# A change to a kernel

A Trainium2 kernel in Tile. Each change is traced through the code before it is run; then its result is given, and at the end why.

## The inputs

From the reference program:

~~~python
D_MODEL = 1024
BATCH = 1
SEQ = 256
DEPTH = 2
D_MIX = D_MODEL
ATT_HEADS = 8
ATT_HEAD_DIM = 64
ATT_WIDTH = ATT_HEADS * ATT_HEAD_DIM
MLSTM_HEADS = 4
MLSTM_HEAD_DIM = 128
MLSTM_WIDTH = MLSTM_HEADS * MLSTM_HEAD_DIM
Q_RANK = 256
N_IDX_HEADS = 8
IDX_DIM = 64
INDEX_TOPK = 256
Q_BLOCK = 128
MLSTM_CHUNK = 64
CONV_WIDTH = 4
FFN_HIDDEN = -(-8 * D_MODEL // (3 * 256)) * 256
ROPE_THETA = 10000.0
EPS = 1e-6
IN_SPLITS = (Q_RANK, ATT_WIDTH, ATT_WIDTH, IDX_DIM, N_IDX_HEADS,
             MLSTM_WIDTH, MLSTM_WIDTH, MLSTM_WIDTH, MLSTM_WIDTH, MLSTM_HEADS, MLSTM_HEADS)
IN_COLS = sum(IN_SPLITS)
kernel_name = "hybrid_dsa_mlstm_sandwich_adaln_block"
_drawn_inputs = setup_inputs
def setup_inputs(seed: int = 0) -> dict:
    key = jax.random.key(seed)
    ks = jax.random.split(key, 24)
    L = DEPTH
    def nrm(k, shape, scale):
        return jax.random.normal(k, shape, jnp.float32) * scale
    def gain(k, shape):
        return 1.0 + 0.05 * jax.random.normal(k, shape, jnp.float32)
    x = nrm(ks[0], (BATCH, SEQ, D_MODEL), 1.0)
    c = nrm(ks[1], (BATCH, D_MODEL), 1.0)
    offsets = jax.random.randint(ks[2], (BATCH, 1), 0, 1024, dtype=jnp.int32)
    positions = (offsets + jnp.arange(SEQ, dtype=jnp.int32)[None, :]).astype(jnp.int32)
    b_fgate = (jnp.linspace(3.0, 6.0, MLSTM_HEADS, dtype=jnp.float32)[None, :]
               + nrm(ks[14], (L, MLSTM_HEADS), 0.1))
    return {
        "x": x,
        "c": c,
        "positions": positions,
        "w_mod": nrm(ks[3], (L, D_MODEL, 6 * D_MODEL), 0.5 * D_MODEL ** -0.5),
        "b_mod": nrm(ks[4], (L, 6 * D_MODEL), 0.01),
        "mix_norm_pre": gain(ks[5], (L, D_MODEL)),
        "mix_norm_post": gain(ks[6], (L, D_MODEL)),
        "w_in": nrm(ks[7], (L, D_MODEL, IN_COLS), D_MODEL ** -0.5),
        "q_latent_norm": gain(ks[8], (L, Q_RANK)),
        "w_q_up": nrm(ks[9], (L, Q_RANK, ATT_WIDTH), Q_RANK ** -0.5),
        "w_qidx_up": nrm(ks[10], (L, Q_RANK, N_IDX_HEADS * IDX_DIM), Q_RANK ** -0.5),
        "conv_w": nrm(ks[11], (L, CONV_WIDTH, 2 * MLSTM_WIDTH), CONV_WIDTH ** -0.5),
        "conv_b": nrm(ks[12], (L, 2 * MLSTM_WIDTH), 0.01),
        "b_igate": nrm(ks[13], (L, MLSTM_HEADS), 0.1),
        "b_fgate": b_fgate,
        "attn_out_norm": gain(ks[15], (L, ATT_WIDTH)),
        "mlstm_out_norm": gain(ks[16], (L, MLSTM_WIDTH)),
        "w_out": nrm(ks[17], (L, D_MIX, D_MODEL), D_MIX ** -0.5),
        "ffn_norm_pre": gain(ks[18], (L, D_MODEL)),
        "ffn_norm_post": gain(ks[19], (L, D_MODEL)),
        "w_gate_up": nrm(ks[20], (L, D_MODEL, 2 * FFN_HIDDEN), D_MODEL ** -0.5),
        "w_down": nrm(ks[21], (L, FFN_HIDDEN, D_MODEL), FFN_HIDDEN ** -0.5),
    }
def setup_inputs(seed=0):
    import zlib
    import numpy as np
    out = dict(_drawn_inputs(seed))
    spreads = {}
    factors = {'conv_b': 24.535,
     'b_igate': 64.0,
     'mlstm_out_norm': 10.975,
     'q_latent_norm': 3.847,
     'attn_out_norm': 5.737,
     'ffn_norm_post': 2.756}
    for name, (base, spread) in spreads.items():
        noise = np.random.default_rng([zlib.crc32(name.encode()), seed]).standard_normal(out[name].shape)
        drawn = base * np.exp(spread * noise) if base else spread * noise
        out[name] = __import__('jax').numpy.asarray(drawn.astype(out[name].dtype))
    for name, factor in factors.items():
        out[name] = (out[name] * factor).astype(out[name].dtype)
    return out
~~~

## The kernel

This version passes the check below. Parts that the changes do not touch are left out, as marked.

~~~python
import math
from contextlib import ExitStack
import numpy as np
import concourse.bass as bass
import concourse.tile as tile
from concourse import mybir
from concourse.masks import make_identity
from concourse._compat import with_exitstack
F32 = mybir.dt.float32
F32R = mybir.dt.float32r
BF16 = mybir.dt.bfloat16
I32 = mybir.dt.int32
AF = mybir.ActivationFunctionType
ALU = mybir.AluOpType
AX = mybir.AxisListType
P = 128
S = 256
NT = S // P
D = 1024
KD = D // P
L = 2
AH, AD = 8, 64
MH, MD = 4, 128
RANK = 256
FFN = 2816
# ... lines 26 to 28 left out
C_CQ, C_KA, C_VA, C_KI = 0, 256, 768, 1280
C_QM, C_KM, C_VM, C_OM, C_IF = 1352, 1864, 2376, 2888, 3400
MASKED = -3.3e38
# ... lines 32 to 39 left out
HEADS = ((0, 2, 4, 6, 1, 3, 5, 7), (0, 2, 1, 3, 4, 6, 5, 7))
SH_M, SC_M, G_M, SH_F, SC_F, G_F = range(6)
ROW_OF = {SC_M: ("Ar", "mix_pre", 1.0), SC_F: ("Ar", "ffn_pre", 1.0), G_M: ("gB", "mix_post", 0.0),
          G_F: ("gB", "ffn_post", 0.0)}
def r3(ap, a):
    return ap.rearrange("p (a b) -> p a b", a=a)
@with_exitstack
def tile_hybrid_decoder(ctx: ExitStack, tc: tile.TileContext, a, out):
    nc = tc.nc
    const = ctx.enter_context(tc.tile_pool(name="const", bufs=1))
    ring = ctx.enter_context(tc.tile_pool(name="ring", bufs=6))
    split = ctx.enter_context(tc.tile_pool(name="split", bufs=5))
    keep = ctx.enter_context(tc.tile_pool(name="keep", bufs=1))
    work = ctx.enter_context(tc.tile_pool(name="work", bufs=2))
    small = ctx.enter_context(tc.tile_pool(name="small", bufs=2))
    psA = ctx.enter_context(tc.tile_pool(name="psA", bufs=4, space=bass.MemoryType.PSUM))
    psB = ctx.enter_context(tc.tile_pool(name="psB", bufs=4, space=bass.MemoryType.PSUM))
    def bankA(name):
        return psA.tile([P, 512], F32, tag="A", name=name)
    def bankB(name):
        return psB.tile([P, 512], F32, tag="B", name=name)
    def t2k(name, dt=F32, n=512):
        return work.tile([P, n], dt, tag="t2k", name=name, bufs=8)
    def load(src, view, name):
        raw = ring.tile([P, 2048], F32, tag="raw", name=name)
# ... lines 65 to 74 stand in the diff
        return hv, lv
    def load_cols(w, c0, name):
        return load(w[:, c0:c0 + 256].rearrange("(k p) n -> p k n", p=P), lambda t: r3(t, 8), name)
    def load_rows(w, r, name):
        return load(w[r * 256:(r + 1) * 256, :].rearrange("(k p) n -> p k n", p=P), lambda t: r3(t, 2), name)
    def mm3(ps, lt, rt, first, last):
        nc.tensor.matmul(ps, lt[0], rt[0], start=first, stop=False)
        nc.tensor.matmul(ps, lt[0], rt[1], start=False, stop=False)
        nc.tensor.matmul(ps, lt[1], rt[0], start=False, stop=last)
# ... lines 84 to 86 left out
    ident = const.tile([P, P], F32, tag="ident", name="ident")
# ... lines 88 to 90 left out
    ones = const.tile([P, 1], F32, tag="ones", name="ones")
    nc.gpsimd.memset(ones, 1.0)
    one4 = ones[:MH, 0:1].to_broadcast([MH, S])
    nc.scalar.activation(crow, crow, AF.Silu)
    pc = bankB("pc")
# ... lines 96 to 124 stand in the diff
        w = load(a["w_mod"][l][c * 256:(c + 1) * 256, b * D:(b + 1) * D].rearrange("(k p) n -> p k n", p=P),
                 lambda t: r3(t, 2), f"wm{l}{b}{c}")
        for kk in range(2):
            k = 2 * c + kk
            if aside:
                o = acc if k == 0 else w[:, kk, :]
                nc.scalar.activation(o, w[:, kk, :], AF.Copy, scale=ccol[:, k:k + 1])
                for n in range(0, D if k else 0, 512):
                    nc.gpsimd.tensor_tensor(acc[:, n:n + 512], acc[:, n:n + 512], o[:, n:n + 512], op=ALU.add)
            elif k == 0:
                nc.vector.tensor_scalar_mul(acc, w[:, kk, :], ccol[:, k:k + 1])
            else:
                nc.vector.scalar_tensor_tensor(acc, w[:, kk, :], ccol[:, k:k + 1], acc, op0=ALU.mult, op1=ALU.add)
        if c == 3:
# ... lines 139 to 150 stand in the diff
        t = small.tile([P, 8], F32, tag=f"A{b}", name=f"A{l}{b}")
        nc.vector.scalar_tensor_tensor(t, mod_of(l, b), add, vec[l][norm], op0=ALU.add, op1=ALU.mult)
        return t
    def as_row(col, tag, nm):
        g = keep.tile([P, D], F32, tag=tag, name=nm)
# ... lines 156 to 167 left out
    def row_rms(halves, nm, between=()):
# ... lines 169 to 176 left out
    def xhalf(i, n):
        return x[:, i, n * 512:(n + 1) * 512]
# ... lines 179 to 186 left out
        return tuple(keep.tile([P, KD, S], F32R, tag=t, name=nm + t) for t in ("hh", "hl"))
    def first_norm(nm):
        xT = [work.tile([P, 4, S], F32, tag="big", name=f"{nm}xT{g}", bufs=3) for g in range(2)]
        for i in range(NT):
            r = row_rms([xhalf(i, 0), xhalf(i, 1)], f"{nm}x{i}")
            for g in range(2):
                xr = t2k(f"{nm}xr{i}{g}")
                nc.vector.tensor_scalar_mul(xr, xhalf(i, g), r)
                ps = bankB(f"{nm}pt{i}{g}")
                for j in range(4):
# ... lines 197 to 229 stand in the diff
        nc.scalar.copy(xs, src)
        pr = bankB(nm + "p")
        nc.tensor.matmul(pr, perm, xs, start=True, stop=True)
        cb = cosT[:, None, :].to_broadcast([P, 2, S])
        sb = sinT[:, None, :].to_broadcast([P, 2, S])
        nc.gpsimd.tensor_tensor(dst, r3(xs, 2), cb, op=ALU.mult)
        b = t2k(nm + "b")
        nc.vector.tensor_mul(r3(b, 2), r3(pr, 2), sb)
# ... lines 238 to 270 stand in the diff
        nc.sync.dma_start(rv[:, :, 72:80], win[:, C_IF:C_IF + 8].rearrange("(k p) n -> p k n", p=P))
        hi, lo = split_half(rv, nm + "wsm")
        ps = bankB(nm + "pki")
        for k in range(KD):
            mm3(ps[:80, :S], (hi[:, k, :], lo[:, k, :]), (h[0][:, k, :], h[1][:, k, :]), k == 0, k == KD - 1)
# ... lines 276 to 283 stand in the diff
        kidx = keep.tile([P, 1, S], F32, tag="kidx", name=nm + "kidx")
        rb = t2k(nm + "kib")
        nc.vector.tensor_mul(kidx[:, 0, :], pr[:, 0:S], cosT)
        nc.vector.tensor_mul(rb[:, :S], pr[:, S:], sinT)
        nc.vector.tensor_add(kidx[:, 0, :], kidx[:, 0, :], rb[:, :S])
        wif = small.tile([P, NT, 16], F32, tag="wif", name=nm + "wif")
        pw = bankB(nm + "pwif")
# ... lines 291 to 305 stand in the diff
        nc.sync.dma_start(rv[:, 1], a["w_q_up"][l].rearrange("(k p) n -> p k n", p=P))
        qT = {}
        for which, name in ((0, "qidx"), (1, "q")):
            qT[name] = keep.tile([P, 4, S], F32, tag=name, name=nm + name)
            uh, ul = split_half(rv[:, which], f"{nm}wup{which}")
# ... lines 311 to 317 left out
            if which == 0:
# ... lines 319 to 323 left out
                rq = small.tile([P, NT], F32, tag="rqm", name=nm + "rqm")
                nc.vector.tensor_scalar(rq, pq[:, 0:NT], EPS, None, op0=ALU.add)
                rq = rsqrt(rq, nm + "rq")
                rs = small.tile([P, NT], F32, tag="rs", name=nm + "rs")
                nc.vector.tensor_scalar(rs, rq, AD ** -0.5, None, op0=ALU.mult)
                wi = small.tile([P, NT, 8], F32, tag="wi", name=nm + "wi")
# ... lines 330 to 335 stand in the diff
            per = 512 // w_
            sc = work.tile([P, S], F32, tag="score", name=f"{nm}sc{i}")
            for h0 in range(0, 8, per):
                ps = bankA(f"{nm}pi{i}{h0}")
                for g in range(per):
                    hd = HEADS[i][h0 + g]
                    b = 64 * (hd % 2)
                    nc.tensor.matmul(ps[:, g * w_:(g + 1) * w_], qT["qidx"][b:b + 64, hd // 2, i * P:(i + 1) * P],
                                     kidx[b:b + 64, 0, :w_], start=True, stop=True)
                rl = t2k(f"{nm}rl{i}{h0}")
                nc.scalar.activation(rl, ps, AF.Relu)
                for g in range(per):
                    hd = HEADS[i][h0 + g]
# ... lines 349 to 353 left out
            nc.gpsimd.affine_select(out=sc[:, i * P:w_], in_=sc[:, i * P:w_], pattern=[[-1, P]], compare_op=ALU.is_ge,
                                    fill=MASKED, base=0, channel_multiplier=1)
            for t in range(NSEL // 8):
                m8 = small.tile([P, 8], F32, tag="m8", name=f"{nm}m8{i}{t}")
                nc.vector.max(out=m8, in_=sc[:, :w_])
                nc.vector.match_replace(out=sc[:, :w_], in_to_replace=m8, in_values=sc[:, :w_], imm_value=TAKEN)
            mk = keep.tile([P, w_], F32, tag=f"mask{i}", name=f"{nm}mk{i}")
            nc.vector.tensor_scalar(mk, sc[:, :w_], 0.5 * (MASKED + TAKEN), OFF, op0=ALU.is_gt, op1=ALU.mult)
# ... lines 362 to 405 stand in the diff
            for j in range(4):
                nc.tensor.transpose(ps[:, j * P:(j + 1) * P], src[:, j * P:(j + 1) * P], ident)
            tk = slice(i * P, (i + 1) * P)
            for j in range(4):
                nc.scalar.activation(cath[:, j0 + j, tk], ps[:, j * P:(j + 1) * P], AF.Identity, scale=gain[:, j:j + 1])
# ... lines 411 to 413 left out
        for i in range(NT):
# ... lines 415 to 418 left out
            for h0 in range(0, 8, 2 * per):
                lm = work.tile([P, 2 * per, w_], F32, tag="big", name=f"{nm}lm{i}{h0}", bufs=3)
                for g0 in range(0, 2 * per, per):
                    ps = bankA(f"{nm}pl{i}{h0}{g0}")
                    for g in range(per):
                        hd = HEADS[i][h0 + g0 + g]
# ... lines 425 to 431 left out
                for g in range(2 * per):
                    hd = HEADS[i][h0 + g]
                    nc.scalar.activation(lm[:, g, :], lm[:, g, :], AF.Exp, bias=mx[:, g:g + 1], accum_out=den[:, hd:hd + 1])
                for g0 in range(0, 2 * per, per):
                    pt = bankA(f"{nm}pT{i}{h0}{g0}")
# ... lines 437 to 442 left out
                    for g in range(per):
                        hd = HEADS[i][h0 + g0 + g]
# ... lines 445 to 454 left out
            nc.vector.tensor_mul(sa, sa, rd)
            nc.vector.tensor_mul(sa, sa, rd)
            nc.vector.tensor_scalar(sa, sa, EPS, None, op0=ALU.add)
            ra = rsqrt(sa, f"{nm}ra{i}")
            nc.vector.tensor_mul(rd, rd, ra)
# ... lines 460 to 521 stand in the diff
            d = small.tile([P, MH], F32, tag="md", name=f"{nm}md{i}")
            nv = numS[:, i, :, MD]
            nc.vector.scalar_tensor_tensor(d, nv, -1.0, nv, op0=ALU.mult, op1=ALU.max)
            nc.vector.tensor_tensor(d, d, uc[:, 1, i, :], op=ALU.max)
            nc.vector.reciprocal(d, d)
            sm = small.tile([P, MH], F32, tag="sm", name=f"{nm}sm{i}")
# ... lines 528 to 534 left out
            mo = t2k(f"{nm}mo{i}")
            for hd in range(MH):
                c = slice(hd * MD, (hd + 1) * MD)
                nc.vector.scalar_tensor_tensor(mo[:, c], numS[:, i, hd, 0:MD], d[:, hd:hd + 1], og[:, i, c],
                                               op0=ALU.mult, op1=ALU.mult)
            to_cat(mo, i, 4, V["mlstm"], f"{nm}cm{i}")
# ... lines 541 to 568 stand in the diff
            up(c + 1)
            between()
            if c < NF - 2:
                down(c)
        down(NF - 2, NF - 1)
        return y
    rowsof = {}
    def stream(blocks, counts, aside=False):
        todo = [(l, b, c) for l, b in blocks for c in range(4)]
        counts = list(counts)
        def some():
            for _ in range(counts.pop(0) if counts else 0):
                l, b, c = todo.pop(0)
                mod_chunk(l, b, c, aside)
                if c == 3 and b in ROW_OF:
# ... lines 584 to 609 stand in the diff
    nc.vector.tensor_scalar_mul(ang, posf, freq)
    nc.vector.tensor_scalar(turns, ang, 1.0 / TWO_PI, ROUND, op0=ALU.mult, op1=ALU.add)
    nc.vector.tensor_scalar(turns, turns, -ROUND, None, op0=ALU.add)
    for part in (PI_HI, PI_MID, PI_LO):
        nc.vector.scalar_tensor_tensor(ang, turns, -part, ang, op0=ALU.mult, op1=ALU.add)
    sinT = const.tile([P, S], F32, tag="sinT", name="sinT")
    cosT = const.tile([P, S], F32, tag="cosT", name="cosT")
    nc.vector.tensor_scalar(posf, ang, PI_IN, -PI_IN, op0=ALU.min, op1=ALU.max)
    nc.scalar.activation(sinT, posf, AF.Sin)
    nc.vector.tensor_scalar(ang, ang, math.pi / 2, None, op0=ALU.add)
    nc.vector.tensor_scalar(turns, ang, math.pi, -TWO_PI, op0=ALU.is_gt, op1=ALU.mult)
# ... lines 621 to 638 stand in the diff
def _shape_constants():
    rot = np.zeros((P, P), np.float32)
    for m in range(P):
        if m % AD < AD // 2:
            rot[m + AD // 2, m] = -1.0
# ... lines 644 to 648 left out
    dup = np.concatenate([eye, eye, rot[:AD, :AD], rot[:AD, :AD]], axis=1)
# ... lines 650 to 665 left out
~~~

## The check

Each version is built for the chip and then run in the instruction-level simulator with its race detector on. The run must end, and the outputs must be finite and agree with the reference within bounds. A version can fail by a data race, a semaphore race, a deadlock, NaN or inf, wrong values, a read of memory that it has not written, or a refusal by the build. The simulator fills memory that was never written with NaN and refuses most reads of bytes that still belong to an earlier tile. Tile gives a tile its slot at its first write; tiles of one tag take their slots in the order in which the code first writes them, while other ready work may be reordered; a deadlock over slots is found when the kernel is built. The race detector takes semaphore waits and drains, with what follows from them, as order. Queue order serves between TensorE's matmuls and transposes, except in the row-tile case below; on another engine it does not order a compute instruction's write after an earlier compute instruction's read, whatever the distance. It also counts as data races, when nothing orders them, two engines on one PSUM bank and 32-partition quadrant, reads included; two matmuls from different row tiles of one tiling mode into one bank and quadrant; and two Pool instructions in which different Q7 cores both read or both write the same 16 partitions, the cores being counted from each operand's start partition. A wait on an engine's compute instruction covers its earlier compute instructions. Most reads of SBUF or PSUM bytes last written under another tensor's name are refused, padding included.

## Change 1, to the kernel above

~~~diff
--- before.py
+++ after.py
@@ -65,10 +65,13 @@
         v = view(raw)
         nc.sync.dma_start(v, src)
         return v
-    def split_half(raw, name, aside=False):
+    def split_half(raw, name, aside=False, tags=None):
         n = raw.shape[1] * raw.shape[2]
-        hi = split.tile([P, 1024], F32R, tag="hi", name=name + "h")
-        lo = split.tile([P, 1024], F32R, tag="lo", name=name + "l")
+        if tags:
+            hi, lo = (keep.tile([P, 1024], F32R, tag=t, name=name + e) for t, e in zip(tags, "hl"))
+        else:
+            hi = split.tile([P, 1024], F32R, tag="hi", name=name + "h")
+            lo = split.tile([P, 1024], F32R, tag="lo", name=name + "l")
         hv, lv = (r3(t[:, :n], raw.shape[1]) for t in (hi, lo))
         nc.scalar.copy(hv, raw)
         (nc.gpsimd if aside else nc.vector).tensor_tensor(lv, raw, hv.bitcast(F32), op=ALU.subtract)
@@ -96,29 +99,33 @@
     nc.tensor.transpose(pc[:, :KD], crow, ident[:KD, :KD])
     ccol = const.tile([P, KD], F32, tag="ccol", name="ccol")
     nc.vector.tensor_copy(ccol, pc[:, :KD])
+    GROUPS = ((("b_mod", 48), ("mix_norm_pre", 8)),
+              (("mix_norm_post", 8), ("ffn_norm_pre", 8), ("ffn_norm_post", 8), ("conv_b", 8), ("attn_out_norm", 4),
+               ("mlstm_out_norm", 4), ("q_latent_norm", 2), ("conv_w", 32)))
     def load_vectors(l):
-        v1 = t2k(f"v1_{l}")[:98, :P]
-        r0 = 0
-        for n, rows in (("b_mod", 48), ("mix_norm_pre", 8), ("mix_norm_post", 8), ("ffn_norm_pre", 8),
-                        ("ffn_norm_post", 8), ("conv_b", 8), ("attn_out_norm", 4), ("mlstm_out_norm", 4),
-                        ("q_latent_norm", 2)):
-            nc.scalar.dma_start(v1[r0:r0 + rows, :], a[n][l].rearrange("(k p) -> k p", p=P))
-            r0 += rows
-        v2 = t2k(f"v2_{l}")[:32, :P]
-        nc.scalar.dma_start(v2, a["conv_w"][l].rearrange("j (k p) -> (j k) p", p=P))
+        vc = const.tile([P, 130], F32, tag="vc", name=f"vc_{l}", bufs=2)
         gb = const.tile([MH, 2], F32, tag="gb", name=f"gb_{l}", bufs=2)
-        nc.scalar.dma_start(gb[:, 0:1], a["b_igate"][l].rearrange("(h o) -> h o", o=1))
-        nc.scalar.dma_start(gb[:, 1:2], a["b_fgate"][l].rearrange("(h o) -> h o", o=1))
-        pv = bankB(f"pvec{l}")
-        nc.tensor.transpose(pv[:, 0:98], v1, ident[:98, :98])
-        nc.tensor.transpose(pv[:, 98:130], v2, ident[:32, :32])
-        vc = const.tile([P, 130], F32, tag="vc", name=f"vc_{l}", bufs=2)
-        nc.vector.tensor_copy(vc, pv[:, :130])
-        return {"b_mod": vc[:, 0:48], "mix_pre": vc[:, 48:56], "mix_post": vc[:, 56:64], "ffn_pre": vc[:, 64:72],
-                "ffn_post": vc[:, 72:80], "conv_b": vc[:, 80:88], "attn": vc[:, 88:92], "mlstm": vc[:, 92:96],
-                "qln": vc[:, 96:98], "conv_w": vc[:, 98:130], "gate_b": gb}
+        vec.append({"b_mod": vc[:, 0:48], "mix_pre": vc[:, 48:56], "mix_post": vc[:, 56:64], "ffn_pre": vc[:, 64:72],
+                    "ffn_post": vc[:, 72:80], "conv_b": vc[:, 80:88], "attn": vc[:, 88:92], "mlstm": vc[:, 92:96],
+                    "qln": vc[:, 96:98], "conv_w": vc[:, 98:130], "gate_b": gb})
+        def group(q):
+            v = t2k(f"v{q}_{l}")[:, :P]
+            r0 = 0
+            for n, rows in GROUPS[q]:
+                src = a[n][l].rearrange("j (k p) -> (j k) p", p=P) if n == "conv_w" else a[n][l].rearrange("(k p) -> k p", p=P)
+                nc.sync.dma_start(v[r0:r0 + rows, :], src)
+                r0 += rows
+            if q:
+                nc.sync.dma_start(gb[:, 0:1], a["b_igate"][l].rearrange("(h o) -> h o", o=1))
+                nc.sync.dma_start(gb[:, 1:2], a["b_fgate"][l].rearrange("(h o) -> h o", o=1))
+            def turn():
+                pv = bankB(f"pvec{l}{q}")
+                nc.tensor.transpose(pv[:, 0:r0], v[:r0, :], ident[:r0, :r0])
+                nc.vector.tensor_copy(vc[:, 56 * q:56 * q + r0], pv[:, 0:r0])
+            return turn
+        return group
     mod, macc, vec = {}, {}, []
-    def mod_chunk(l, b, c, aside=False):
+    def mod_chunk(l, b, c, aside=False, before=None):
         if c == 0:
             macc[l, b] = work.tile([P, D], F32, tag="macc", name=f"macc{l}{b}", bufs=2)
         acc = macc[l, b]
@@ -139,12 +146,12 @@
             if l not in mod:
                 mod[l] = const.tile([P, 48], F32, tag="mod", name=f"mod{l}", bufs=2)
             m = mod[l][:, b * 8:b * 8 + 8]
-            for g in range(2):
-                ps = bankB(f"pm{l}{b}{g}")
-                for j in range(4):
-                    nc.tensor.transpose(ps[:, j * P:(j + 1) * P], acc[:, (4 * g + j) * P:(4 * g + j + 1) * P], ident)
-                nc.vector.tensor_reduce(out=m[:, 4 * g:4 * g + 4], in_=r3(ps, 4), axis=AX.X, op=ALU.add)
-            nc.vector.tensor_add(m, m, vec[l]["b_mod"][:, b * 8:b * 8 + 8])
+            if before:
+                before()
+            ps = bankB(f"pm{l}{b}")
+            for j in range(8):
+                nc.tensor.matmul(ps[:, j:j + 1], acc[:, j * P:(j + 1) * P], ones, start=True, stop=True)
+            nc.vector.tensor_add(m, ps[:, 0:8], vec[l]["b_mod"][:, b * 8:b * 8 + 8])
     def mod_of(l, b):
         return mod[l][:, b * 8:b * 8 + 8]
     def scaled(l, b, norm, add):
@@ -197,33 +204,35 @@
                     nc.tensor.transpose(ps[:, j * P:(j + 1) * P], xr[:, j * P:(j + 1) * P], ident)
                 nc.scalar.copy(xT[g][:, :, i * P:(i + 1) * P], r3(ps, 4))
         return xT
-    def first_h(xT, A, B, nm):
+    def first_h(xT, B, nm):
         hh, hl = new_h(nm)
         for j in range(KD):
-            s = xT[j // 4][:, j % 4, :]
-            nc.scalar.activation(hh[:, j, :], s, AF.Identity, scale=A[:, j:j + 1], bias=B[:, j:j + 1])
-            nc.vector.tensor_scalar(s, s, A[:, j:j + 1], B[:, j:j + 1], op0=ALU.mult, op1=ALU.add)
-            nc.vector.tensor_sub(hl[:, j, :], s, hh[:, j, :].bitcast(F32))
+            nc.scalar.activation(hh[:, j, :], xT[j // 4][:, j % 4, :], AF.Identity, bias=B[:, j:j + 1])
+        for j in range(KD):
+            nc.vector.scalar_tensor_tensor(hl[:, j, :], xT[j // 4][:, j % 4, :], B[:, j:j + 1], hh[:, j, :].bitcast(F32),
+                                           op0=ALU.add, op1=ALU.subtract)
         return hh, hl
     def next_h(y, gB, Arow, B, nm):
         hh, hl = new_h(nm)
+        pts = {}
         for i in range(NT):
             add_normed(y, gB, i, nm)
             r = row_rms([xhalf(i, 0), xhalf(i, 1)], f"{nm}x{i}")
             for g in range(2):
                 xr = t2k(f"{nm}xr{i}{g}")
                 nc.vector.scalar_tensor_tensor(xr, xhalf(i, g), r, Arow[:, g * 512:(g + 1) * 512], op0=ALU.mult, op1=ALU.mult)
-                ps = bankB(f"{nm}pt{i}{g}")
+                ps = pts[i, g] = bankA(f"{nm}pt{i}{g}")
                 for j in range(4):
                     nc.tensor.transpose(ps[:, j * P:(j + 1) * P], xr[:, j * P:(j + 1) * P], ident)
                 tk = slice(i * P, (i + 1) * P)
                 for jj in range(4):
                     j = 4 * g + jj
                     nc.scalar.activation(hh[:, j, tk], ps[:, jj * P:(jj + 1) * P], AF.Identity, bias=B[:, j:j + 1])
-                for jj in range(4):
-                    j = 4 * g + jj
-                    nc.vector.scalar_tensor_tensor(hl[:, j, tk], ps[:, jj * P:(jj + 1) * P], B[:, j:j + 1],
-                                                   hh[:, j, tk].bitcast(F32), op0=ALU.add, op1=ALU.subtract)
+        for i in range(NT):
+            tk = slice(i * P, (i + 1) * P)
+            for j in range(KD):
+                nc.vector.scalar_tensor_tensor(hl[:, j, tk], pts[i, j // 4][:, j % 4 * P:(j % 4 + 1) * P], B[:, j:j + 1],
+                                               hh[:, j, tk].bitcast(F32), op0=ALU.add, op1=ALU.subtract)
         return hh, hl
     def rope(dst, src, nm):
         xs = t2k(nm + "x")
@@ -238,33 +247,59 @@
         nc.vector.tensor_add(dst, dst, r3(b, 2))
     def feat(ps, raw, h, nm, aside=False):
         for m in range(2):
-            w = split_half(raw[:, :, m * P:(m + 1) * P], f"{nm}{m}", aside)
+            w = split_half(raw[:, :, m * P:(m + 1) * P], f"{nm}{m}", aside and m == 1)
             for k in range(KD):
                 mm3(ps[:, m * S:(m + 1) * S], (w[0][:, k, :], w[1][:, k, :]), (h[0][:, k, :], h[1][:, k, :]),
                     k == 0, k == KD - 1)
     def tok(ps, raw, h, nm, aside=False):
-        ws = [split_half(raw[:, 4 * g:4 * g + 4, :], f"{nm}{g}", aside) for g in range(2)]
+        ws = [split_half(raw[:, 4 * g:4 * g + 4, :], f"{nm}{g}", aside and g == 1) for g in range(2)]
         for i in range(NT):
             for k in range(KD):
                 w = ws[k // 4]
                 mm3(ps[:, i * 256:(i + 1) * 256], (h[0][:, k, i * P:(i + 1) * P], h[1][:, k, i * P:(i + 1) * P]),
                     (w[0][:, k % 4, :], w[1][:, k % 4, :]), k == 0, k == KD - 1)
+    EARLY = (("q", "kT"), ("va", "vm"), ("numS", "qidx"), None)
+    def early_split(w, cols, nm):
+        out = []
+        for q, c0 in enumerate(cols):
+            raw = load_cols(w, c0, f"{nm}{q}")
+            out.append([split_half(raw[:, 4 * g:4 * g + 4, :], f"{nm}{q}{g}", tags=EARLY[2 * q + g]) for g in range(2)])
+        return out
+    def tok_early(pss, wss, h):
+        for i in range(NT):
+            tk, o = slice(i * P, (i + 1) * P), slice(i * 256, (i + 1) * 256)
+            for low in range(2):
+                for ps, ws in zip(pss, wss):
+                    for k in range(KD):
+                        hi, lo = (t[:, k % 4, :] for t in ws[k // 4])
+                        if low:
+                            nc.tensor.matmul(ps[:, o], h[1][:, k, tk], hi, start=False, stop=k == KD - 1)
+                        else:
+                            nc.tensor.matmul(ps[:, o], h[0][:, k, tk], hi, start=k == 0, stop=False)
+                            nc.tensor.matmul(ps[:, o], h[0][:, k, tk], lo, start=False, stop=False)
     def rows(y, raws, hs, first, last, nm):
         ws = []
         for j, raw in enumerate(raws):
             for kk in range(2):
                 ws.append((hs[j], split_half(raw[:, kk:kk + 1, :], f"{nm}{j}{kk}")))
         for i in range(NT):
-            for q, ((hh, hl, k0), w) in enumerate(ws):
-                k = k0 + q % 2
-                for n in range(2):
-                    mm3(y[i][n], (hh[:, k, i * P:(i + 1) * P], hl[:, k, i * P:(i + 1) * P]),
-                        (w[0][:, 0, n * 512:(n + 1) * 512], w[1][:, 0, n * 512:(n + 1) * 512]),
-                        first and q == 0, last and q == len(ws) - 1)
-    def mixer(l, h, between):
+            for n0 in range(2 if last else 1):
+                for q, ((hh, hl, k0), w) in enumerate(ws):
+                    k = k0 + q % 2
+                    for n in ((n0,) if last else (0, 1)):
+                        mm3(y[i][n], (hh[:, k, i * P:(i + 1) * P], hl[:, k, i * P:(i + 1) * P]),
+                            (w[0][:, 0, n * 512:(n + 1) * 512], w[1][:, 0, n * 512:(n + 1) * 512]),
+                            first and q == 0, last and q == len(ws) - 1)
+    def mixer(l, h, between, early, hook):
         win, V = a["w_in"][l], vec[l]
         nm = f"m{l}"
         nc.scalar.preload_act_table_set("natural_log_exp_and_others")
+        pvm = [bankB(f"{nm}pvm{g}") for g in range(2)]
+        tok_early(pvm, early, h)
+        vm = keep.tile([P, NT, MH, MD + 1], F32, tag="vm", name=nm + "vm")
+        nc.gpsimd.memset(vm[:, :, :, MD:MD + 1], 1.0)
+        for g in range(2):
+            nc.scalar.copy(vm[:, :, 2 * g:2 * g + 2, 0:MD], pvm[g].rearrange("p (i a b) -> p i a b", i=NT, a=2))
         raw = ring.tile([P, 2048], F32, tag="raw", name=nm + "wsm")
         rv = r3(raw[:, :640], 8)
         nc.sync.dma_start(rv[:, :, 0:72], win[:, C_KI:C_KI + 72].rearrange("(k p) n -> p k n", p=P))
@@ -276,8 +311,16 @@
         xs = t2k(nm + "kix")
         nc.scalar.copy(xs[:80, :S], ps[:80, :S])
         pcq = bankB(nm + "pcq")
-        feat(pcq, load_cols(win, C_CQ, nm + "wcq"), h, nm + "wcq")
-        between()
+        feat(pcq, load_cols(win, C_CQ, nm + "wcq"), h, nm + "wcq", True)
+        sq = t2k(nm + "sq")
+        nc.scalar.activation(sq, pcq, AF.Square, scale=1.0 / 16.0)
+        cqh, cql = (r3(t2k(nm + n, F32R), 2) for n in ("cqh", "cql"))
+        for m in range(2):
+            nc.scalar.activation(cqh[:, m, :], pcq[:, m * S:(m + 1) * S], AF.Identity, scale=V["qln"][:, m:m + 1])
+        for m in range(2):
+            s = pcq[:, m * S:(m + 1) * S]
+            nc.vector.scalar_tensor_tensor(cql[:, m, :], s, V["qln"][:, m:m + 1], cqh[:, m, :].bitcast(F32),
+                                           op0=ALU.mult, op1=ALU.subtract)
         pr = bankB(nm + "kir")
         for m in range(2):
             nc.tensor.matmul(pr[:, m * S:(m + 1) * S], dup[:, m * P:(m + 1) * P], xs[:64, :S], start=True, stop=True)
@@ -291,15 +334,10 @@
         for i in range(NT):
             nc.tensor.transpose(pw[:, i * 80:(i + 1) * 80], xs[:80, i * P:(i + 1) * P], ident[:80, :80])
         nc.vector.tensor_copy(wif, r3(pw[:, :160], 2)[:, :, 64:80])
-        sq = t2k(nm + "sq")
-        nc.scalar.activation(sq, pcq, AF.Square, scale=1.0 / 16.0)
-        cqh, cql = (r3(t2k(nm + n, F32R), 2) for n in ("cqh", "cql"))
-        for m in range(2):
-            nc.scalar.activation(cqh[:, m, :], pcq[:, m * S:(m + 1) * S], AF.Identity, scale=V["qln"][:, m:m + 1])
-        for m in range(2):
-            s = pcq[:, m * S:(m + 1) * S]
-            nc.vector.scalar_tensor_tensor(cql[:, m, :], s, V["qln"][:, m:m + 1], cqh[:, m, :].bitcast(F32),
-                                           op0=ALU.mult, op1=ALU.subtract)
+        kT = keep.tile([P, 4, S], F32, tag="kT", name=nm + "kT")
+        pka = [bankB(f"{nm}pka0")]
+        feat(pka[0], load_cols(win, C_KA, f"{nm}wka0"), h, f"{nm}wka0", True)
+        rope(kT[:, 0:2, :], pka[0], f"{nm}rka0")
         raw = ring.tile([P, 2048], F32, tag="raw", name=nm + "wup")
         rv = raw.rearrange("p (w k n) -> p w k n", w=2, k=2)
         nc.sync.dma_start(rv[:, 0], a["w_qidx_up"][l].rearrange("(k p) n -> p k n", p=P))
@@ -330,6 +368,51 @@
                 for i in range(NT):
                     nc.vector.tensor_scalar(wi[:, i, :], wif[:, i, 0:8], (8 * 64) ** -0.5, rq[:, i:i + 1],
                                             op0=ALU.mult, op1=ALU.mult)
+        pka.append(bankB(f"{nm}pka1"))
+        feat(pka[1], load_cols(win, C_KA + 256, f"{nm}wka1"), h, f"{nm}wka1", True)
+        rope(kT[:, 2:4, :], pka[1], f"{nm}rka1")
+        pg = bankA(nm + "pgt")
+        for i in range(NT):
+            for g in range(2):
+                nc.tensor.transpose(pg[:MH, g * S + i * P:g * S + (i + 1) * P], wif[:, i, 8 + 4 * g:12 + 4 * g], ident)
+        M = keep.tile([MH, S], F32, tag="M", name=nm + "M")
+        ga, gc = (t2k(nm + n) for n in ("ga", "gc"))
+        u, lf, t0 = ga[:MH, 0:S], ga[:MH, S:], gc[:MH, 0:S]
+        gb = V["gate_b"]
+        nc.vector.tensor_scalar(u, pg[:MH, 0:S], gb[:, 0:1], None, op0=ALU.add)
+        nc.vector.tensor_scalar(lf, pg[:MH, S:2 * S], gb[:, 1:2], None, op0=ALU.add)
+        nc.vector.scalar_tensor_tensor(t0, lf, -1.0, lf, op0=ALU.mult, op1=ALU.max)
+        nc.scalar.activation(t0, t0, AF.Exp, scale=-1.0)
+        nc.scalar.activation(t0, t0, AF.Ln, bias=1.0)
+        nc.vector.scalar_tensor_tensor(lf, lf, 0.0, t0, op0=ALU.min, op1=ALU.subtract)
+        nc.vector.tensor_tensor_scan(t0, one4, lf, 0.0, op0=ALU.mult, op1=ALU.add)
+        nc.vector.tensor_sub(u, u, t0)
+        nc.vector.tensor_tensor_scan(M, one4, u, 0.0, op0=ALU.mult, op1=ALU.max)
+        nc.vector.tensor_add(lf, t0, M)
+        pu = bankA(nm + "pu")
+        for i in range(NT):
+            nc.tensor.transpose(pu[:, i * 4:i * 4 + 4], u[:, i * P:(i + 1) * P], ident[:MH, :MH])
+            nc.tensor.transpose(pu[:, 8 + i * 4:12 + i * 4], lf[:, i * P:(i + 1) * P], ident[:MH, :MH])
+        uc = small.tile([P, 2, NT, MH], F32, tag="uc", name=nm + "uc")
+        ucf = uc.rearrange("p a b c -> p (a b c)")
+        nc.vector.tensor_copy(ucf[:, 0:8], pu[:, 0:8])
+        nc.scalar.activation(ucf[:, 8:16], pu[:, 8:16], AF.Exp, scale=-1.0)
+        Ws = []
+        for hp in range(2):
+            pM = bankA(f"{nm}pM{hp}")
+            for j in range(2):
+                nc.tensor.matmul(pM[:, j * S:(j + 1) * S], ident[:MH, 2 * hp + j:2 * hp + j + 1].to_broadcast([MH, P]), M,
+                                 start=True, stop=True)
+            W = work.tile([P, 2, 384], F32, tag="big", name=f"{nm}W{hp}", bufs=3)
+            Ws.append(W)
+            for j in range(2):
+                hd = 2 * hp + j
+                nc.scalar.activation(W[:, j, 0:S], pM[:, j * S:(j + 1) * S], AF.Exp, scale=-1.0, bias=uc[:, 0, 0, hd:hd + 1])
+                nc.scalar.activation(W[:, j, S:S + P], pM[:, j * S + P:(j + 1) * S], AF.Exp, scale=-1.0,
+                                     bias=uc[:, 0, 1, hd:hd + 1])
+            for o in (0, S):
+                nc.gpsimd.affine_select(out=W[:, :, o:o + P], in_=W[:, :, o:o + P], pattern=[[0, 2], [1, P]],
+                                        compare_op=ALU.is_ge, fill=0.0, base=0, channel_multiplier=-1)
         mask = []
         for i in range(NT):
             w_ = P * (i + 1)
@@ -362,44 +445,48 @@
             nc.gpsimd.affine_select(out=mk[:, i * P:w_], in_=mk[:, i * P:w_], pattern=[[-1, P]], compare_op=ALU.is_ge,
                                     fill=OFF, base=0, channel_multiplier=1)
             mask.append(mk)
-        pg = bankA(nm + "pgt")
-        for i in range(NT):
+        conv = {}
+        for which, c0 in ((0, C_QM), (1, C_KM)):
+            conv[which] = keep.tile([P, 4, S], F32, tag=f"conv{which}", name=f"{nm}cv{which}")
             for g in range(2):
-                nc.tensor.transpose(pg[:MH, g * S + i * P:g * S + (i + 1) * P], wif[:, i, 8 + 4 * g:12 + 4 * g], ident)
-        M = keep.tile([MH, S], F32, tag="M", name=nm + "M")
-        ga, gc = (t2k(nm + n) for n in ("ga", "gc"))
-        u, lf, t0 = ga[:MH, 0:S], ga[:MH, S:], gc[:MH, 0:S]
-        gb = V["gate_b"]
-        nc.vector.tensor_scalar(u, pg[:MH, 0:S], gb[:, 0:1], None, op0=ALU.add)
-        nc.vector.tensor_scalar(lf, pg[:MH, S:2 * S], gb[:, 1:2], None, op0=ALU.add)
-        nc.vector.scalar_tensor_tensor(t0, lf, -1.0, lf, op0=ALU.mult, op1=ALU.max)
-        nc.scalar.activation(t0, t0, AF.Exp, scale=-1.0)
-        nc.scalar.activation(t0, t0, AF.Ln, bias=1.0)
-        nc.vector.scalar_tensor_tensor(lf, lf, 0.0, t0, op0=ALU.min, op1=ALU.subtract)
-        nc.vector.tensor_tensor_scan(t0, one4, lf, 0.0, op0=ALU.mult, op1=ALU.add)
-        nc.vector.tensor_sub(u, u, t0)
-        nc.vector.tensor_tensor_scan(M, one4, u, 0.0, op0=ALU.mult, op1=ALU.max)
-        nc.vector.tensor_add(lf, t0, M)
-        pu = bankA(nm + "pu")
-        for i in range(NT):
-            nc.tensor.transpose(pu[:, i * 4:i * 4 + 4], u[:, i * P:(i + 1) * P], ident[:MH, :MH])
-            nc.tensor.transpose(pu[:, 8 + i * 4:12 + i * 4], lf[:, i * P:(i + 1) * P], ident[:MH, :MH])
-        uc = small.tile([P, 2, NT, MH], F32, tag="uc", name=nm + "uc")
-        ucf = uc.rearrange("p a b c -> p (a b c)")
-        nc.vector.tensor_copy(ucf[:, 0:8], pu[:, 0:8])
-        nc.scalar.activation(ucf[:, 8:16], pu[:, 8:16], AF.Exp, scale=-1.0)
-        kT = keep.tile([P, 4, S], F32, tag="kT", name=nm + "kT")
-        for g in range(2):
-            ps = bankB(f"{nm}pka{g}")
-            feat(ps, load_cols(win, C_KA + g * 256, f"{nm}wka{g}"), h, f"{nm}wka{g}")
-            between()
-            rope(kT[:, 2 * g:2 * g + 2, :], ps, f"{nm}rka{g}")
+                ps = bankB(f"{nm}pqk{which}{g}")
+                feat(ps, load_cols(win, c0 + g * 256, f"{nm}wqk{which}{g}"), h, f"{nm}wqk{which}{g}", True)
+                between()
+                for m in range(2):
+                    j = which * 4 + g * 2 + m
+                    s, o = ps[:, m * S:(m + 1) * S], conv[which][:, 2 * g + m, :]
+                    nc.scalar.activation(o, s, AF.Identity, scale=V["conv_w"][:, 24 + j:25 + j], bias=V["conv_b"][:, j:j + 1])
+                for m in range(2):
+                    j = which * 4 + g * 2 + m
+                    s, o = ps[:, m * S:(m + 1) * S], conv[which][:, 2 * g + m, :]
+                    for d in range(1, 4):
+                        tap = 3 - d
+                        nc.vector.scalar_tensor_tensor(o[:, d:], s[:, :S - d], V["conv_w"][:, tap * 8 + j:tap * 8 + j + 1],
+                                                       o[:, d:], op0=ALU.mult, op1=ALU.add)
+                o = conv[which][:, 2 * g:2 * g + 2, :]
+                nc.scalar.activation(o, o, AF.Silu)
         va = keep.tile([P, NT, 512], F32, tag="va", name=nm + "va")
         for g in range(2):
             ps = bankB(f"{nm}pva{g}")
-            tok(ps, load_cols(win, C_VA + g * 256, f"{nm}wva{g}"), h, f"{nm}wva{g}")
+            tok(ps, load_cols(win, C_VA + g * 256, f"{nm}wva{g}"), h, f"{nm}wva{g}", True)
             between()
             nc.scalar.copy(va[:, :, g * 256:(g + 1) * 256], r3(ps, 2))
+        numS = keep.tile([P, NT, MH, MD + 1], F32, tag="numS", name=nm + "numS")
+        for hp in range(2):
+            num = [bankA(f"{nm}num{i}{hp}") for i in range(NT)]
+            for j in range(2):
+                hd, W = 2 * hp + j, Ws[hp][:, j, :]
+                ps = bankB(f"{nm}pqk{hd}")
+                nc.tensor.matmul(ps[:, 0:S], conv[1][:, hd, 0:P], conv[0][:, hd, :], start=True, stop=True)
+                nc.tensor.matmul(ps[:, S:S + P], conv[1][:, hd, P:S], conv[0][:, hd, P:S], start=True, stop=True)
+                nc.vector.scalar_tensor_tensor(W, ps[:, :384], MD ** -0.5, W, op0=ALU.mult, op1=ALU.mult)
+                c = slice(j * (MD + 1), (j + 1) * (MD + 1))
+                nc.tensor.matmul(num[0][:, c], W[:, 0:P], vm[:, 0, hd, :], start=True, stop=True)
+                nc.tensor.matmul(num[1][:, c], W[:, P:S], vm[:, 0, hd, :], start=True, stop=False)
+                nc.tensor.matmul(num[1][:, c], W[:, S:S + P], vm[:, 1, hd, :], start=False, stop=True)
+            for i in range(NT):
+                nc.scalar.copy(numS[:, i, 2 * hp:2 * hp + 2, :], r3(num[i][:, :2 * (MD + 1)], 2))
+            between()
         cath, catl = new_h(nm + "cat")
         def to_cat(src, i, j0, gain, nm_):
             ps = bankA(nm_ + "p")
@@ -460,62 +547,10 @@
             ao = t2k(f"{nm}ao{i}")
             nc.vector.tensor_mul(r3(ao, 8), r3(po, 8), rd[:, :, None].to_broadcast([P, 8, 64]))
             to_cat(ao, i, 0, V["attn"], f"{nm}ca{i}")
-        conv = {}
-        for which, c0 in ((0, C_QM), (1, C_KM)):
-            conv[which] = keep.tile([P, 4, S], F32, tag=f"conv{which}", name=f"{nm}cv{which}")
-            for g in range(2):
-                ps = bankB(f"{nm}pqk{which}{g}")
-                feat(ps, load_cols(win, c0 + g * 256, f"{nm}wqk{which}{g}"), h, f"{nm}wqk{which}{g}")
-                between()
-                for m in range(2):
-                    j = which * 4 + g * 2 + m
-                    s, o = ps[:, m * S:(m + 1) * S], conv[which][:, 2 * g + m, :]
-                    nc.scalar.activation(o, s, AF.Identity, scale=V["conv_w"][:, 24 + j:25 + j], bias=V["conv_b"][:, j:j + 1])
-                for m in range(2):
-                    j = which * 4 + g * 2 + m
-                    s, o = ps[:, m * S:(m + 1) * S], conv[which][:, 2 * g + m, :]
-                    for d in range(1, 4):
-                        tap = 3 - d
-                        nc.vector.scalar_tensor_tensor(o[:, d:], s[:, :S - d], V["conv_w"][:, tap * 8 + j:tap * 8 + j + 1],
-                                                       o[:, d:], op0=ALU.mult, op1=ALU.add)
-                o = conv[which][:, 2 * g:2 * g + 2, :]
-                nc.scalar.activation(o, o, AF.Silu)
-        vm = keep.tile([P, NT, MH, MD + 1], F32, tag="vm", name=nm + "vm")
-        nc.gpsimd.memset(vm[:, :, :, MD:MD + 1], 1.0)
-        for g in range(2):
-            ps = bankB(f"{nm}pvm{g}")
-            tok(ps, load_cols(win, C_VM + g * 256, f"{nm}wvm{g}"), h, f"{nm}wvm{g}")
-            between()
-            nc.scalar.copy(vm[:, :, 2 * g:2 * g + 2, 0:MD], ps.rearrange("p (i a b) -> p i a b", i=NT, a=2))
-        numS = keep.tile([P, NT, MH, MD + 1], F32, tag="numS", name=nm + "numS")
-        for hp in range(2):
-            num = [bankB(f"{nm}num{i}{hp}") for i in range(NT)]
-            pM = bankB(f"{nm}pM{hp}")
-            for j in range(2):
-                nc.tensor.matmul(pM[:, j * S:(j + 1) * S], ident[:MH, 2 * hp + j:2 * hp + j + 1].to_broadcast([MH, P]), M,
-                                 start=True, stop=True)
-            for j in range(2):
-                hd = 2 * hp + j
-                ps = bankB(f"{nm}pqk{hd}")
-                nc.tensor.matmul(ps[:, 0:S], conv[1][:, hd, 0:P], conv[0][:, hd, :], start=True, stop=True)
-                nc.tensor.matmul(ps[:, S:S + P], conv[1][:, hd, P:S], conv[0][:, hd, P:S], start=True, stop=True)
-                W = work.tile([P, 384], F32, tag="W", name=f"{nm}W{hd}")
-                nc.scalar.activation(W[:, 0:S], pM[:, j * S:(j + 1) * S], AF.Exp, scale=-1.0, bias=uc[:, 0, 0, hd:hd + 1])
-                nc.scalar.activation(W[:, S:S + P], pM[:, j * S + P:(j + 1) * S], AF.Exp, scale=-1.0, bias=uc[:, 0, 1, hd:hd + 1])
-                for o in (0, S):
-                    nc.gpsimd.affine_select(out=W[:, o:o + P], in_=W[:, o:o + P], pattern=[[1, P]], compare_op=ALU.is_ge,
-                                            fill=0.0, base=0, channel_multiplier=-1)
-                nc.vector.scalar_tensor_tensor(W, ps[:, :384], MD ** -0.5, W, op0=ALU.mult, op1=ALU.mult)
-                c = slice(j * (MD + 1), (j + 1) * (MD + 1))
-                nc.tensor.matmul(num[0][:, c], W[:, 0:P], vm[:, 0, hd, :], start=True, stop=True)
-                nc.tensor.matmul(num[1][:, c], W[:, P:S], vm[:, 0, hd, :], start=True, stop=False)
-                nc.tensor.matmul(num[1][:, c], W[:, S:S + P], vm[:, 1, hd, :], start=False, stop=True)
-            for i in range(NT):
-                nc.scalar.copy(numS[:, i, 2 * hp:2 * hp + 2, :], r3(num[i][:, :2 * (MD + 1)], 2))
         og = keep.tile([P, NT, 512], F32, tag="qidx", name=nm + "og")
         for g in range(2):
             ps = bankB(f"{nm}pom{g}")
-            tok(ps, load_cols(win, C_OM + g * 256, f"{nm}wom{g}"), h, f"{nm}wom{g}")
+            tok(ps, load_cols(win, C_OM + g * 256, f"{nm}wom{g}"), h, f"{nm}wom{g}", True)
             between()
             nc.scalar.activation(og[:, :, g * 256:(g + 1) * 256], r3(ps, 2), AF.Sigmoid)
         for i in range(NT):
@@ -541,28 +576,40 @@
         y = [[bankA(f"{nm}y{i}{n}") for n in range(2)] for i in range(NT)]
         for r in (0, 2):
             raws = [load_rows(a["w_out"][l], q, f"{nm}wo{q}") for q in (r, r + 1)]
+            if r:
+                hook()
             rows(y, raws, [(cath, catl, 2 * q) for q in (r, r + 1)], r == 0, r == 2, f"{nm}wo{r}")
         return y
-    def ffn(l, h, between):
+    def ffn(l, h, between, early, hook):
         nm = f"f{l}"
         gu, dn = a["w_gate_up"][l], a["w_down"][l]
         y = [[bankA(f"{nm}y{i}{n}") for n in range(2)] for i in range(NT)]
         hid = {}
         def up(c):
-            pg = bankB(f"{nm}pg{c}")
-            feat(pg, load_cols(gu, c * 256, f"{nm}wg{c}"), h, f"{nm}wg{c}")
-            pu = bankB(f"{nm}pu{c}")
-            feat(pu, load_cols(gu, FFN + c * 256, f"{nm}wu{c}"), h, f"{nm}wu{c}")
+            pg, pu = bankB(f"{nm}pg{c}"), bankB(f"{nm}pu{c}")
+            if c == 0:
+                tok_early((pg, pu), early, h)
+            else:
+                feat(pg, load_cols(gu, c * 256, f"{nm}wg{c}"), h, f"{nm}wg{c}")
+                feat(pu, load_cols(gu, FFN + c * 256, f"{nm}wu{c}"), h, f"{nm}wu{c}")
             s = t2k(f"{nm}s{c}")
             nc.scalar.activation(s, pg, AF.Silu)
             t = t2k(f"{nm}t{c}")
             nc.vector.tensor_mul(t, pu, s)
             th = keep.tile([P, 2, 2, S], F32R, tag=f"conv{c % 2}", name=f"{nm}th{c}")
+            if c == 0:
+                t, tt = bankB(f"{nm}pt{c}"), t
+                for m in range(2):
+                    for i in range(NT):
+                        nc.tensor.transpose(t[:, m * S + i * P:m * S + (i + 1) * P],
+                                            tt[:, i * 256 + m * P:i * 256 + (m + 1) * P], ident)
             nc.scalar.copy(th[:, 0], r3(t, 2))
             nc.vector.tensor_sub(th[:, 1], r3(t, 2), th[:, 0].bitcast(F32))
             hid[c] = (th[:, 0], th[:, 1], 0)
         def down(*cs):
             raws = [load_rows(dn, c, f"{nm}wd{c}") for c in cs]
+            if len(cs) > 1:
+                hook()
             rows(y, raws, [hid.pop(c) for c in cs], cs[0] == 0, cs[-1] == NF - 1, f"{nm}wd{cs[0]}")
         up(0)
         for c in range(NF - 1):
@@ -584,26 +631,15 @@
                     tag, norm, add = ROW_OF[b]
                     rowsof[l, b] = as_row(scaled(l, b, norm, add), tag, f"row{l}{b}")
         return some
-    during = [(stream([(0, G_M), (0, SC_F), (0, SH_F)], [1] * 12, True),
+    during = [(stream([(0, G_M), (0, SC_F), (0, SH_F)], [1, 2, 1, 2] + [1] * 6),
                stream([(0, G_F), (1, SC_M), (1, SH_M), (1, G_M)], [0, 0] + [2] * 8)),
-              (stream([(1, SC_F), (1, SH_F)], [0, 0] + [1] * 8, True), stream([(1, G_F)], [0, 0] + [1] * 4))]
-    nc.sync.dma_start(x, a["x"][0].rearrange("(i p) d -> p i d", p=P))
-    vec.append(load_vectors(0))
-    xT = first_norm("n0")
-    for c in range(4):
-        mod_chunk(0, SC_M, c)
-    A0 = scaled(0, SC_M, "mix_pre", 1.0)
-    for c in range(4):
-        mod_chunk(0, SH_M, c)
-    h = first_h(xT, A0, mod_of(0, SH_M), "n0")
-    perm = const.tile([P, P], F32, tag="perm", name="perm")
-    nc.scalar.dma_start(perm, a["rot"])
-    dup = const.tile([AD, 2 * P], F32, tag="dup", name="dup")
-    nc.scalar.dma_start(dup, a["dup"])
+              (stream([(1, SC_F), (1, SH_F)], [1] * 8), stream([(1, G_F)], [0, 0] + [1] * 4))]
+    posi = t2k("posi", I32, S)
+    nc.scalar.dma_start(posi, bass.AP(tensor=a["positions"].tensor, offset=a["positions"].offset, ap=[[0, P], [1, S]]))
     freq = const.tile([P, 1], F32, tag="freq", name="freq")
     nc.scalar.dma_start(freq, a["freq"])
-    posi = t2k("posi", I32, S)
-    nc.scalar.dma_start(posi, bass.AP(tensor=a["positions"].tensor, offset=a["positions"].offset, ap=[[0, P], [1, S]]))
+    nc.sync.dma_start(x, a["x"][0].rearrange("(i p) d -> p i d", p=P))
+    turns_of = [load_vectors(0)]
     angt, ang2 = t2k("angt"), t2k("ang2")
     posf, ang, turns = angt[:, :S], angt[:, S:], ang2[:, :S]
     nc.vector.tensor_copy(posf, posi)
@@ -621,18 +657,47 @@
     nc.vector.tensor_add(ang, ang, turns)
     nc.vector.tensor_scalar(ang, ang, PI_IN, -PI_IN, op0=ALU.min, op1=ALU.max)
     nc.scalar.activation(cosT, ang, AF.Sin)
+    xT = first_norm("n0")
+    first = turns_of[0](0)
+    for c in range(4):
+        mod_chunk(0, SC_M, c, before=first if c == 3 else None)
+    A0 = scaled(0, SC_M, "mix_pre", 1.0)
+    for j in range(KD):
+        s = xT[j // 4][:, j % 4, :]
+        nc.gpsimd.tensor_scalar(s, s, A0[:, j:j + 1], None, op0=ALU.mult)
+    for c in range(4):
+        mod_chunk(0, SH_M, c)
+    early = early_split(a["w_in"][0], (C_VM, C_VM + 256), "m0wvm")
+    rest = turns_of[0](1)
+    perm = const.tile([P, P], F32, tag="perm", name="perm")
+    nc.sync.dma_start(perm, a["rot"])
+    dup = const.tile([AD, 2 * P], F32, tag="dup", name="dup")
+    nc.sync.dma_start(dup, a["dup"])
+    h = first_h(xT, mod_of(0, SH_M), "n0")
+    rest()
     for l in range(L):
-        y = mixer(l, h, during[l][0])
+        nxt = {}
+        def to_ffn():
+            nxt["w"] = early_split(a["w_gate_up"][l], (0, FFN), f"f{l}we")
+        def to_mixer():
+            if l + 1 < L:
+                nxt["w"] = early_split(a["w_in"][l + 1], (C_VM, C_VM + 256), f"m{l + 1}wvm")
+        if l + 1 < L:
+            turns_of.append(load_vectors(1))
+        y = mixer(l, h, during[l][0], early, to_ffn)
         h = next_h(y, rowsof[l, G_M], rowsof[l, SC_F], mod_of(l, SH_F), f"nf{l}")
-        if l == 0:
-            vec.append(load_vectors(1))
-        y = ffn(l, h, during[l][1])
+        if l + 1 < L:
+            for q in range(2):
+                turns_of[1](q)()
+        y = ffn(l, h, during[l][1], nxt["w"], to_mixer)
         if l + 1 < L:
             h = next_h(y, rowsof[l, G_F], rowsof[l + 1, SC_M], mod_of(l + 1, SH_M), f"nm{l}")
+            early = nxt["w"]
         else:
             for i in range(NT):
                 add_normed(y, rowsof[l, G_F], i, "last")
-                nc.sync.dma_start(out[0, i * P:(i + 1) * P, :], x[:, i, :])
+                for n in range(2):
+                    nc.sync.dma_start(out[0, i * P:(i + 1) * P, n * 512:(n + 1) * 512], xhalf(i, n))
 _INS = ["x", "c", "positions", "w_mod", "b_mod", "mix_norm_pre", "mix_norm_post", "w_in", "q_latent_norm", "w_q_up",
         "w_qidx_up", "conv_w", "conv_b", "b_igate", "b_fgate", "attn_out_norm", "mlstm_out_norm", "w_out",
         "ffn_norm_pre", "ffn_norm_post", "w_gate_up", "w_down"]
~~~

### Trace

1. Inventory, in diff order.
- `split_half`: optional `tags`, which take `keep` slots (bufs=1) instead of the `split` ring.
- `load_vectors`: two groups, each a t2k tile `v`, a bankB `pv` and a column range of `vc`.
- `mod_chunk`: `before` hook, one bank `pm`, matmuls against `ones`.
- `first_h`: no A any more. `next_h`: four bankA `pts`, with `hl` deferred.
- `feat`/`tok`: Pool subtracts for the second half only.
- `early_split`, `tok_early`: tags q, kT, va, vm, numS, qidx and one ring pair.
- `rows`: column-half order when last.
- `mixer`: vm first, keys and gates early, `Ws` in tag "big", `num` and `pM` in bankA, attention later, `hook`.
- `ffn`: chunk 0 token-major and transposed, `hook`.
- Streams recounted; the prologue reordered; output in halves.

2. Vector groups. Group 0 has 48+8=56 rows and group 1 has 8+8+8+8+4+4+2+32=74. `vc[:, 56 * q:56 * q + r0]` covers 0:56 and 56:130. The dictionary has mix_post at 56, ffn_pre 64, ffn_post 72, conv_b 80, attn 88, mlstm 92, qln 96, conv_w 98: the same order. The transpose reads only `v[:r0, :]`, all written by DMA. `turn` captures the final `r0`.

3. Is any `vc` column read before it is written? Layer 0: `first` runs inside `mod_chunk(0, SC_M, 3)` before the add of `b_mod` and before `scaled(... "mix_pre" ...)`; both lie in 0:56. `rest()` runs before the mixer, whose first reader beyond column 56 is `V["qln"]`. Layer 1: `vec[1]` exists before mixer 0, but that mixer's stream names only layer 0. Both groups are turned before `ffn(0)`, whose stream is the first to use layer 1. `gb` is loaded in group 1. No early read remains.

4. Modulation sum. `matmul(ps[:, j:j + 1], acc[:, j*P:...], ones, start=True, stop=True)` gives a [128,1] sum over partitions, the old transpose and reduce. Eight starts share one bank; the Trainium skill's PSUM page says a start clears bits and not data, and no column accumulates twice, so each survives. The add has one PSUM input.

5. Prologue. Pool multiplies `xT` by A0 in place, SBUF only with a [P,1] scalar; then `hh` = s + B and `hl` = (s + B) − hh, as formerly. The Pool operands all start at partition 0, so each core keeps its own partitions. The sine work now precedes `first_norm`, using posi, angt and ang2: three of eight t2k slots, then freed.

6. Early tags. For `q=0,g=0` q/kT, `q=0,g=1` va/vm, `q=1,g=0` numS/qidx, last one pair from the ring. Each is 4096 bytes, within the 4096 or 4128 already owned by the tag. Can a bufs=1 slot deadlock? Mixer 0: `tok_early` reads all of them before vm's memset, the first new write of any of those tags. `to_ffn` runs at r=2, after `to_cat(mo...)`, the last reader of numS and og; q, kT, va and vm were finished by the attention and num loops. The FFN then reads them in `up(0)`. `to_mixer` runs at the last `down`, long afterwards. Every release is by earlier code that needs nothing later.

7. The ring pair. At r=2: one early pair, then four from `rows`, which makes five, exactly bufs=5; the four of r=0 are released by matmuls already queued. `next_h` takes none; `tok_early` frees the early pair before `up(1)` splits. The same at the last `down`. Raw ring: 2+2 of 6.

8. PSUM A in `next_h`: y holds four banks. Row 0: `add_normed(y, gB, 0, nm)` is taken from its arguments to read `y[0]` (its body is left out); that frees two, used by `pts[0,0]` and `pts[0,1]`. Row 1 frees two more for `pts[1,*]`. Total four. The final `hl` loop releases them; the FFN's y is first written in `down(0)`, after `up(1)`. No cycle follows from the visible lines.

9. `tok_early` accumulation. For i=0 each bank starts at k=0 of low=0 and stops at k=7 of low=1; only then does i=1 start in the same bank. The alternation is between two banks. The three products equal `mm3`'s. `vm` takes (i, a, b) from columns i*256+a*128+b: right; the ones column is memset.

10. FFN chunk 0. `t, tt = bankB(...), t` evaluates the old t first. The transpose places token tile i, feature half m at `m * S + i * P`, the layout `r3(t, 2)` expects. pg, pu and pt are three of four bankB.

11. Mixer gates and W. `wif` is copied before `pg` reads it. The Ws tiles are 3072 bytes in a 4096-byte tag with three slots; both are held until the num loop, and the `lm` tiles come later in code. `pattern=[[0, 2], [1, P]]` with multiplier −1 keeps column ≥ partition for both heads, on 0:128 and 256:384; both blocks are diagonal. `num[1]` finishes j=0 before j=1 starts. bankA: num 2, pM and pu already freed.

12. t2k pressure: around the first key rope, kix, sq, cqh, cql, kib, rope x and b make seven. Could the query ropes run short? kix, kib and the rope pair are read by queued work, and slots come from a free pool, so the live count stays under eight; the lines 311–317 are left out.

13. Streams. Mixer calls: 4 conv + 2 va + 2 num + 2 og = 10; counts 1+2+1+2+6=12 chunks = three blocks. Layer 1: eight over ten calls. FFN: 10 calls, 16 and 4 chunks. All rows exist before `next_h`.

14. Pool subtract for halves m=1/g=1: both inputs and the output are SBUF, F32R out with the F32 bitcast in; the elementwise add class is a Pool operation. Tile waits cover its readers. Last `rows`: q runs fully for n0=0, then 1, with `last` at the final q, each y in its own bank.

15. Weighing: nothing fails on the visible lines. The riskiest new access is the `keep` slot reuse by `early_split`, closed by `tok_early(pvm, early, h)` standing before vm's first write and by the hooks standing after the last `to_cat`. The forecast is a pass, with residual doubt in slot pressure in omitted lines.

Verdict before the run: it passes the check (chance of passing: 80 in 100).

### Result

The version passed the check.

## Why change 1 passed

A near version read memory that it had not written, or went out of bounds:

~~~text
RuntimeError: Attempt to read data for sbuf tensor mod0_193 (id: 42) accessed memory that's uninitialized
~~~

From that version to this one:

~~~diff
--- before.py
+++ after.py
@@ -632,5 +632,5 @@
                     rowsof[l, b] = as_row(scaled(l, b, norm, add), tag, f"row{l}{b}")
         return some
-    during = [(stream([(0, G_M), (0, SC_F), (0, SH_F)], [1] * 12),
+    during = [(stream([(0, G_M), (0, SC_F), (0, SH_F)], [1, 2, 1, 2] + [1] * 6),
                stream([(0, G_F), (1, SC_M), (1, SH_M), (1, G_M)], [0, 0] + [2] * 8)),
               (stream([(1, SC_F), (1, SH_F)], [1] * 8), stream([(1, G_F)], [0, 0] + [1] * 4))]
~~~

The tightest place is the count of `between()` calls in the mixer. The change drops five of them (one after the `wcq` load, two in the key loop, two in the `vm` loop) and adds two in the `numS` loop. The printed lines leave four convolution calls, two for `va`, two for `numS` and two for `og`: ten, against thirteen before.

Each call pops one entry: `for _ in range(counts.pop(0) if counts else 0)`. The stream over `[(0, G_M), (0, SC_F), (0, SH_F)]` holds twelve chunks. `[1, 2, 1, 2] + [1] * 6` runs 6 + 6 = 12 of them in ten calls.

The near version's `[1] * 12` ran ten, so chunks 2 and 3 of `SH_F` stayed in `todo`. The write of `m` stands under `if c == 3:`, so the `SH_F` columns of `mod0`, 24 to 31, were never written. `next_h(y, rowsof[l, G_M], rowsof[l, SC_F], mod_of(l, SH_F), ...)` then reads them as the bias `B[:, j:j + 1]`. The message names `mod0_193` as uninitialized; it gives no reading instruction, so that bias is the likely reader.

The rule comes from the code: the counts popped by the calls that really happen must add up to the chunks queued.

On a chip. No chip run of this version is shown, and a pass in the simulator leaves that open.

The trace in hindsight. The forecast was right. Step 13 decided it: "Mixer calls: 4 conv + 2 va + 2 num + 2 og = 10; counts 1+2+1+2+6=12 chunks" recounts correctly, as do eight chunks for layer 1 and 16 and 4 over ten FFN calls. It closes the near version's fault, though it speaks of "All rows" where the exposed value is the `SH_F` bias, and step 15 ranked the `keep` slots as riskiest instead. One detail is false: step 6 calls `to_cat(mo...)` the last reader of numS and og, but it reads only `mo`; the `scalar_tensor_tensor` that writes `mo` just before reads numS and og, and `hook()` still comes after both, so the conclusion holds. Step 8 rested on the unprinted body of `add_normed`, and step 12 on lines left out. The pass settles the slot doubts of steps 6, 7, 8 and 12 for the build and simulator only.

To carry over. When a change removes or adds calls to a hook that drains a work list by a list of counts, recount the calls that remain and check that the counts popped by then cover every chunk whose result is read next.
